# Rescheduling of the rotary tables, the query and key rotary steps and the KV statistics across ScalarE, VectorE and GpSimd

A Trainium2 kernel in raw Bass, reviewed for correctness before it was run.

## The reference

~~~python
import math
import jax, jax.numpy as jnp
from jax import lax
import numpy as np
D_MODEL = 1024
BATCH = 1
SEQ = 256
DEPTH = 2
N_HEADS = 8
QK_NOPE_DIM = 64
QK_ROPE_DIM = 32
V_HEAD_DIM = 64
Q_LORA_RANK = 384
KV_LORA_RANK = 256
ROPE_THETA = 10000.0
Q_BLOCK = 128
CONV_CHANNELS = 512
CONV_WIDTH = 31
POOL_WINDOWS = (2, 4, 8, 16)
POOL_GROUPS = 4
POOL_CHANNELS = 512
POOL_GROUP_DIM = POOL_CHANNELS // POOL_GROUPS
N_BRANCHES = 3
D_FF = -(-8 * D_MODEL // (3 * 256)) * 256
EPS = 1e-6
IN_WIDTHS = (Q_LORA_RANK, KV_LORA_RANK, QK_ROPE_DIM, 2 * CONV_CHANNELS, POOL_CHANNELS, N_BRANCHES * D_MODEL)
D_IN = sum(IN_WIDTHS)
kernel_name = "hybrid_mla_conformer_pool_gated_block"
def rms_norm(x, g):
    x32 = x.astype(jnp.float32)
    y = x32 * lax.rsqrt(jnp.mean(x32 * x32, axis=-1, keepdims=True) + EPS)
    return (y * g.astype(jnp.float32)).astype(x.dtype)
def layer_norm(x, g, b):
    x32 = x.astype(jnp.float32)
    mu = jnp.mean(x32, axis=-1, keepdims=True)
    xc = x32 - mu
    y = xc * lax.rsqrt(jnp.mean(xc * xc, axis=-1, keepdims=True) + EPS)
    return (y * g.astype(jnp.float32) + b.astype(jnp.float32)).astype(x.dtype)
def rope_tables(positions):
    inv_freq = ROPE_THETA ** (-jnp.arange(0, QK_ROPE_DIM, 2, dtype=jnp.float32) / QK_ROPE_DIM)
    ang = positions.astype(jnp.float32)[..., None] * inv_freq
    return jnp.cos(ang), jnp.sin(ang)
def apply_rope(x, cos, sin):
    x32 = x.astype(jnp.float32)
    half = x32.shape[-1] // 2
    x1, x2 = x32[..., :half], x32[..., half:]
    out = jnp.concatenate([x1 * cos - x2 * sin, x2 * cos + x1 * sin], axis=-1)
    return out.astype(x.dtype)
def mla_branch(c_q, c_kv, k_rope_raw, cos, sin, q_norm, w_uq, kv_norm, w_uk, w_uv, w_o):
    B, S, _ = c_q.shape
    q = (rms_norm(c_q, q_norm) @ w_uq).reshape(B, S, N_HEADS, QK_NOPE_DIM + QK_ROPE_DIM)
    q_nope = q[..., :QK_NOPE_DIM]
    q_rope = apply_rope(q[..., QK_NOPE_DIM:], cos[:, :, None, :], sin[:, :, None, :])
    c_kv_n = rms_norm(c_kv, kv_norm)
    k_nope = (c_kv_n @ w_uk).reshape(B, S, N_HEADS, QK_NOPE_DIM)
    v = (c_kv_n @ w_uv).reshape(B, S, N_HEADS, V_HEAD_DIM)
    k_rope = apply_rope(k_rope_raw, cos, sin)
    nb = S // Q_BLOCK
    qn_blocks = q_nope.reshape(B, nb, Q_BLOCK, N_HEADS, QK_NOPE_DIM).transpose(1, 0, 2, 3, 4)
    qr_blocks = q_rope.reshape(B, nb, Q_BLOCK, N_HEADS, QK_ROPE_DIM).transpose(1, 0, 2, 3, 4)
    starts = jnp.arange(nb, dtype=jnp.int32) * Q_BLOCK
    key_idx = jnp.arange(S, dtype=jnp.int32)
    scale = 1.0 / math.sqrt(QK_NOPE_DIM + QK_ROPE_DIM)
    def attend(args):
        qn, qr, start = args
        s = jnp.einsum('bqhd,bkhd->bhqk', qn, k_nope) + jnp.einsum('bqhr,bkr->bhqk', qr, k_rope)
        s = s.astype(jnp.float32) * scale
        q_idx = start + jnp.arange(Q_BLOCK, dtype=jnp.int32)
        causal = key_idx[None, :] <= q_idx[:, None]
        s = jnp.where(causal[None, None], s, -jnp.inf)
        p = jax.nn.softmax(s, axis=-1).astype(v.dtype)
        return jnp.einsum('bhqk,bkhd->bqhd', p, v)
    o = lax.map(attend, (qn_blocks, qr_blocks, starts))
    o = o.transpose(1, 0, 2, 3, 4).reshape(B, S, N_HEADS * V_HEAD_DIM)
    return o @ w_o
def conv_branch(u, conv_w, conv_b, ln_g, ln_b, w_out):
    a, g = jnp.split(u, 2, axis=-1)
    h = a * jax.nn.sigmoid(g)
    h = lax.conv_general_dilated(h, conv_w[:, None, :], window_strides=(1,),
                                 padding=[(CONV_WIDTH - 1, 0)],
                                 dimension_numbers=('NWC', 'WIO', 'NWC'),
                                 feature_group_count=CONV_CHANNELS) + conv_b
    h = jax.nn.silu(layer_norm(h, ln_g, ln_b))
    return h @ w_out
def pool_branch(u, pool_w, pool_scale, w_out):
    B, S, _ = u.shape
    u32 = u.astype(jnp.float32).reshape(B, S, POOL_GROUPS, POOL_GROUP_DIM)
    cs = jnp.cumsum(u32, axis=1)
    t = jnp.arange(S, dtype=jnp.int32)
    outs = []
    for gi, w in enumerate(POOL_WINDOWS):
        c = cs[:, :, gi]
        lag = jnp.pad(c, ((0, 0), (w, 0), (0, 0)))[:, :S]
        count = jnp.minimum(t + 1, w).astype(jnp.float32)[None, :, None]
        outs.append((c - lag) / count)
    pooled = jnp.stack(outs, axis=2)
    d = (pooled - u32).astype(u.dtype)
    m = jnp.einsum('bsgc,gcd->bsgd', d, pool_w).reshape(B, S, POOL_CHANNELS) * pool_scale
    return m @ w_out
def mixer_sublayer(x, cos, sin, norm_pre, w_in, q_norm, w_uq, kv_norm, w_uk, w_uv, w_attn_o,
                   conv_w, conv_b, conv_ln_g, conv_ln_b, w_conv_o, pool_w, pool_scale, w_pool_o,
                   w_mix_o, norm_post):
    B, S, D = x.shape
    h = rms_norm(x, norm_pre)
    z = h @ w_in
    split_at = [int(v) for v in np.cumsum(IN_WIDTHS)[:-1]]
    c_q, c_kv, k_r, u_conv, u_pool, gate_logits = jnp.split(z, split_at, axis=-1)
    y_attn = mla_branch(c_q, c_kv, k_r, cos, sin, q_norm, w_uq, kv_norm, w_uk, w_uv, w_attn_o)
    y_conv = conv_branch(u_conv, conv_w, conv_b, conv_ln_g, conv_ln_b, w_conv_o)
    y_pool = pool_branch(u_pool, pool_w, pool_scale, w_pool_o)
    gates = jax.nn.sigmoid(gate_logits.astype(jnp.float32)).astype(x.dtype).reshape(B, S, N_BRANCHES, D)
    merged = gates[:, :, 0] * y_attn + gates[:, :, 1] * y_conv + gates[:, :, 2] * y_pool
    return rms_norm(merged @ w_mix_o, norm_post)
def ffn_sublayer(x, norm_pre, w_gate, w_up, w_down, norm_post):
    h = rms_norm(x, norm_pre)
    y = (jax.nn.silu(h @ w_gate) * (h @ w_up)) @ w_down
    return rms_norm(y, norm_post)
def setup_inputs(seed: int = 0) -> dict:
    key = jax.random.key(seed)
    ks = jax.random.split(key, 32)
    L, D = DEPTH, D_MODEL
    def dense(k, shape, fan_in):
        return jax.random.normal(k, shape, jnp.float32) * fan_in ** -0.5
    def gain(k, shape):
        return 1.0 + 0.02 * jax.random.normal(k, shape, jnp.float32)
    x = jax.random.normal(ks[0], (BATCH, SEQ, D), jnp.float32)
    offsets = jax.random.randint(ks[1], (BATCH, 1), 0, 4096, dtype=jnp.int32)
    positions = offsets + jnp.arange(SEQ, dtype=jnp.int32)[None, :]
    return {
        "x": x,
        "positions": positions,
        "mix_norm_pre": gain(ks[2], (L, D)),
        "w_in": dense(ks[3], (L, D, D_IN), D),
        "q_norm": gain(ks[4], (L, Q_LORA_RANK)),
        "w_uq": dense(ks[5], (L, Q_LORA_RANK, N_HEADS * (QK_NOPE_DIM + QK_ROPE_DIM)), Q_LORA_RANK),
        "kv_norm": gain(ks[6], (L, KV_LORA_RANK)),
        "w_uk": dense(ks[7], (L, KV_LORA_RANK, N_HEADS * QK_NOPE_DIM), KV_LORA_RANK),
        "w_uv": dense(ks[8], (L, KV_LORA_RANK, N_HEADS * V_HEAD_DIM), KV_LORA_RANK),
        "w_attn_o": dense(ks[9], (L, N_HEADS * V_HEAD_DIM, D), N_HEADS * V_HEAD_DIM),
        "conv_w": dense(ks[10], (L, CONV_WIDTH, CONV_CHANNELS), CONV_WIDTH),
        "conv_b": 0.02 * jax.random.normal(ks[11], (L, CONV_CHANNELS), jnp.float32),
        "conv_ln_g": gain(ks[12], (L, CONV_CHANNELS)),
        "conv_ln_b": 0.02 * jax.random.normal(ks[13], (L, CONV_CHANNELS), jnp.float32),
        "w_conv_o": dense(ks[14], (L, CONV_CHANNELS, D), CONV_CHANNELS),
        "pool_w": dense(ks[15], (L, POOL_GROUPS, POOL_GROUP_DIM, POOL_GROUP_DIM), POOL_GROUP_DIM),
        "pool_scale": 1.0 + 0.1 * jax.random.normal(ks[16], (L, POOL_CHANNELS), jnp.float32),
        "w_pool_o": dense(ks[17], (L, POOL_CHANNELS, D), POOL_CHANNELS),
        "w_mix_o": dense(ks[18], (L, D, D), D),
        "mix_norm_post": gain(ks[19], (L, D)),
        "ffn_norm_pre": gain(ks[20], (L, D)),
        "w_gate": dense(ks[21], (L, D, D_FF), D),
        "w_up": dense(ks[22], (L, D, D_FF), D),
        "w_down": dense(ks[23], (L, D_FF, D), D_FF),
        "ffn_norm_post": gain(ks[24], (L, D)),
    }
def reference(x, positions, mix_norm_pre, w_in, q_norm, w_uq, kv_norm, w_uk, w_uv, w_attn_o,
              conv_w, conv_b, conv_ln_g, conv_ln_b, w_conv_o, pool_w, pool_scale, w_pool_o,
              w_mix_o, mix_norm_post, ffn_norm_pre, w_gate, w_up, w_down, ffn_norm_post):
    cos, sin = rope_tables(positions)
    h = x
    for l in range(DEPTH):
        h = h + mixer_sublayer(h, cos, sin, mix_norm_pre[l], w_in[l], q_norm[l], w_uq[l], kv_norm[l],
                               w_uk[l], w_uv[l], w_attn_o[l], conv_w[l], conv_b[l], conv_ln_g[l],
                               conv_ln_b[l], w_conv_o[l], pool_w[l], pool_scale[l], w_pool_o[l],
                               w_mix_o[l], mix_norm_post[l])
        h = h + ffn_sublayer(h, ffn_norm_pre[l], w_gate[l], w_up[l], w_down[l], ffn_norm_post[l])
    return h
_drawn_inputs = setup_inputs
def setup_inputs(seed=0):
    import zlib
    import numpy as np
    out = dict(_drawn_inputs(seed))
    spreads = {}
    factors = {'q_norm': 8.0,
     'kv_norm': 8.0,
     'conv_ln_g': 12.088,
     'conv_ln_b': 21.094,
     'ffn_norm_post': 3.576,
     'pool_scale': 3.719}
    for name, (base, spread) in spreads.items():
        noise = np.random.default_rng([zlib.crc32(name.encode()), seed]).standard_normal(out[name].shape)
        drawn = base * np.exp(spread * noise) if base else spread * noise
        out[name] = __import__('jax').numpy.asarray(drawn.astype(out[name].dtype))
    for name, factor in factors.items():
        out[name] = (out[name] * factor).astype(out[name].dtype)
    return out
~~~

## The kernel before

This version passed the check below.

Parts that the change does not touch are left out, as marked.

~~~python
from contextlib import ExitStack
import concourse.bass as bass
import numpy as np
from concourse import mybir
F32 = mybir.dt.float32
F32R = mybir.dt.float32r
I32 = mybir.dt.int32
ALU = mybir.AluOpType
ACT = mybir.ActivationFunctionType
AX_X = mybir.AxisListType.X
P = 128
LAYERS, SEQ, D = 2, 256, 1024
TOK = SEQ // P
KD = D // P
HEADS, NOPE, ROPE, VDIM = 8, 64, 32, 64
QK = NOPE + ROPE
HR = ROPE // 2
Q_RANK, KV_RANK = 384, 256
CONV, TAPS = 512, 31
CT = CONV // P
POOL_WINDOWS = (2, 4, 8, 16)
D_FF = 2816
FT = D_FF // P
EPS = 1e-6
SCALE = float(1.0 / np.sqrt(QK))
MASKED = -3.0e38
TWO_PI = 6.283185307179586
PI_BELOW = 3.1415925
ROUND = 12582912.0
TURN = (6.28125, 0.0019350051879882812, 3.01991598196e-07)
WU = 1024
RING = 4
(U_G, U_A, U_CQ, U_CKV, U_Q, U_POOL, U_K, U_V, U_MT, U_GATE, U_POOLO, U_CONVO, U_ATTNO, U_MIX, U_FFN,
 U_LAST, U_DOWN, UNITS) = (0, 4, 8, 12, 16, 19, 23, 24, 25, 26, 50, 54, 58, 62, 70, 110, 114, 136)
CKV_W = KV_RANK + ROPE
FULL_CHUNKS = 5
LAST_W = D_FF - 512 * FULL_CHUNKS
A_G, A_CQ, A_Q, A_K = 0, 1, 2, 3
B_A, B_CKV, B_POOL, B_V = 0, 1, 2, 3
ACC_GATE, ACC_POOLO, ACC_CONVO, ACC_ATTNO, ACC_MIX, ACC_FFN, ACC_LAST, ACC_DOWN, ACC_USES = (
    4, 7, 8, 9, 10, 11, 16, 17, 18)
T_X, T_HC, T_CQ, T_CKV, T_Q, T_MT, T_K, T_P, T_M, T_F, T_H, T_HLAST, T_USES = (
    0, 4, 6, 8, 10, 14, 16, 20, 30, 34, 38, 48, 50)
T_O0, T_O1 = T_P + 4, T_P + 9
M_Q, M_D, M_MEAN, M_VAR, M_S, M_USES = 0, 2, 4, 5, 6, 14
R_X, R_CQ, R_CKV, R_MIX, R_F, R_DOWN, NSTAT = 0, 2, 4, 6, 8, 10, 12
STAT_WIDTH = [D, D, Q_RANK, Q_RANK, KV_RANK, KV_RANK, D, D, D, D, D, D]
C_PRE, C_PREF, C_QN, C_KVN, C_PS, C_CB, C_LG, C_LB, C_CW, NPAR = 0, 8, 16, 19, 21, 25, 29, 33, 37, 161
K_ID, K_FREQ, K_ONE, K_MASK, K_BAND, NCONST = 0, 128, 144, 272, 400, 1936
BANDW = SEQ + P
H_CKV, H_CQ, H_O, H_CONV, H_POOL, H_Q = 3, 0, 0, 5, 9, 13
STEPS = HEADS // 2 * TOK
SHARE = 6
OWN = TAPS - SHARE
DVE_STEPS = 107
LAST_UNIT = (
# ... lines 57 to 60 left out
FULL_COUNT = (15, 16)
def full_count(pair, use):
    return use + 1 - (use > ACC_MIX) - (pair == 0 and use > A_Q)
MISC_FULL = (3, 2)
TP_FULL = (T_USES // 2, T_USES // 2 - 1)
# ... lines 66 to 75 left out
def build(nc, W, par_d, const_d, gain_d, x_d, pos_d, out_d):
    with ExitStack() as ctx:
        def sb(name, shape, dt=F32):
            return ctx.enter_context(nc.sbuf_tensor(name, shape, dt))
        def sem(name):
            return ctx.enter_context(nc.semaphore(name))
# ... lines 82 to 134 left out
        acc = ctx.enter_context(nc.psum_tensor("acc", [P, 4, 512], F32))
        tp = ctx.enter_context(nc.psum_tensor("tp", [P, 2, 512], F32))
        misc = ctx.enter_context(nc.psum_tensor("misc", [P, 2, 512], F32))
# ... lines 138 to 232 left out
        def _(pe):
# ... lines 234 to 240 left out
            with pe.Fori(0, LAYERS) as l:
# ... lines 242 to 247 left out
                def bank_free(b, use):
                    pe.wait_ge(free[b], l * ACC_USES + (use + 1))
                def tok_mm(u, t, kts, width, banks, srcT, first, last):
                    s_hi, s_lo = srcT
# ... lines 252 to 259 left out
                XT, HT = (xT_hi, xT_lo), (hT_hi, hT_lo)
# ... lines 261 to 329 left out
                for t in range(TOK):
                    pe.wait_ge(free[2 + t], l * ACC_USES + (B_A + 2))
                    transposes(T_HC + t, [(hc[:, t, c * P:(c + 1) * P], P) for c in range(CT)])
                def cq_transposes():
                    for t in range(TOK):
                        pe.wait_ge(free[t], l * ACC_USES + (A_CQ + 2))
                        transposes(T_CQ + t, [(cq[:, t, c * P:(c + 1) * P], P) for c in range(3)])
                col_group(U_CKV, 4, 2, CKV_W, 1, B_CKV, XT, before_third=cq_transposes)
                for i in range(3):
                    unit_ready(U_Q + i)
                    for t in range(TOK):
                        if i == 0:
                            stored_T(T_CQ + t)
                            bank_free(t, A_Q)
                            pe.wait_ge(misc_free[t], l * (M_USES // 2) + 1)
                        mm = tok_mm(U_Q + i, t, [i], 384, [acc[:, t, 0:384], misc[:, t, 0:384]], HT, 0, 2)
                        if t == 1:
# ... lines 347 to 349 left out
                for t in range(TOK):
                    pe.wait_ge(free[2 + t], l * ACC_USES + (B_CKV + 2))
                    transposes(T_CKV + t, [(cq[:, t, c * P:(c + 1) * P], P) for c in range(3, 5)])
                col_group(U_POOL, 4, 2, 512, 1, B_POOL, XT)
                def q_transposes(hh):
                    for t in range(TOK):
                        if hh == 0:
                            pe.wait_ge(q_roped, l * TOK + (t + 1))
                        transposes(T_Q + 2 * hh + t, [(q_sb[:, t, h * QK:(h + 1) * QK], QK)
                                                      for h in range(4 * hh, 4 * hh + 4)])
# ... lines 360 to 363 left out
                for t in range(TOK):
                    pe.wait_ge(free[2 + t], l * ACC_USES + (B_POOL + 2))
                pe.wait_ge(band_in, 16)
                for h in range(2):
                    pe.wait_ge(misc_free[h], l * (M_USES // 2) + (M_D // 2 + 1))
                    for g in range(2 * h, 2 * h + 2):
                        band = const[:, K_BAND + g * BANDW:K_BAND + (g + 1) * BANDW]
# ... lines 371 to 379 left out
                for h in range(2):
                    pe.wait_ge(misc_free[h], l * (M_USES // 2) + (M_D // 2 + 2))
                    b = (T_MT + h) % 2
                    pe.wait_ge(tp_free[b], l * (T_USES // 2) + ((T_MT + h) // 2 + 1))
# ... lines 384 to 389 left out
                with pe.Fori(0, 3) as j:
                    for g in range(2):
                        for i in range(4):
                            u = U_GATE + 4 * g + i
                            pe.wait_ge(lo_done, l * UNITS + j * 8 + (RING + u + 1))
                            for t in range(TOK):
                                b = 2 * g + t
                                if i == 0:
                                    pe.wait_ge(free[b], l * ACC_USES + j + (ACC_GATE + 1))
                                mm = tok_mm(u, t, [2 * i, 2 * i + 1], 512, [acc[:, b, :]], XT, 0, KD - 1)
                                if t == 1:
# ... lines 401 to 432 left out
                pe.wait_ge(conv_pool, l * CT + CT)
                pe.wait_ge(misc_free[0], l * (M_USES // 2) + (M_MEAN // 2 + 1))
                for c in range(CT):
                    mm = pe.matmul(misc[:, 0, 0:SEQ], ones, cacc[:, c, :], start=c == 0, stop=c == CT - 1)
# ... lines 437 to 439 left out
                def scores(n):
                    hp, t = n // 2, n % 2
                    keys = (t + 1) * P
                    if n == 0 or n == 4:
                        for k in range(2):
                            stored_T(T_K + n // 2 + k)
                    pe.wait_ge(misc_free[n % 2], l * (M_USES // 2) + ((M_S + n) // 2 + 1))
                    for i in range(2):
                        h = 2 * hp + i
# ... lines 449 to 468 left out
                def o_transposes(n, half):
                    for t in range(TOK):
                        m = 4 * half + 2 + t
                        pe.wait_ge(misc_free[t], l * (M_USES // 2) + ((M_S + m) // 2 + 2))
                    transposes(n, [(o_sb[:, t, c * P:(c + 1) * P], P)
                                   for c in range(2 * half, 2 * half + 2) for t in range(TOK)])
                for n in range(STEPS):
# ... lines 476 to 491 left out
                    if n == 0:
                        pe.wait_ge(sq_summed, l + 1)
                        pe.wait_ge(misc_free[1], l * (M_USES // 2) + (M_VAR // 2 + 1))
                        for t in range(TOK):
                            mm = pe.matmul(misc[:, 1, t:t + 1], cacc_odd[:, t * P:(t + 1) * P], ones[:, 0:1],
# ... lines 497 to 528 left out
                with pe.Fori(0, FULL_CHUNKS - 1) as j:
                    for g in range(2):
                        for i in range(4):
                            u = U_FFN + 8 + 4 * g + i
                            pe.wait_ge(lo_done, l * UNITS + j * 8 + (RING + u + 1))
                            for t in range(TOK):
                                b = 2 * g + t
                                if i == 0:
                                    pe.wait_ge(free[b], l * ACC_USES + j + (ACC_FFN + 2))
                                mm = tok_mm(u, t, [2 * i, 2 * i + 1], 512, [acc[:, b, :]], XT, 0, KD - 1)
                                if t == 1:
# ... lines 540 to 542 left out
                        if g == 0:
                            for t in range(TOK):
                                pe.wait_ge(free[2 + t], l * ACC_USES + j + (ACC_FFN + 2))
                                pe.wait_ge(tp_free[t], l * (T_USES // 2) + j + (T_H // 2 + 1))
                                for c in range(4):
# ... lines 548 to 551 left out
                for t in range(TOK):
                    pe.wait_ge(free[2 + t], l * ACC_USES + (ACC_LAST + 1))
                    transposes(T_HLAST - 2 + t, [(hid[:, t, c * P:(c + 1) * P], P) for c in range(4)])
                col_group(U_LAST + 2, 2, 4, LAST_W, 1, ACC_LAST, XT)
                def down_waits(i):
                    if i == 2:
                        for t in range(TOK):
                            pe.wait_ge(free[2 + t], l * ACC_USES + (ACC_LAST + 2))
                            transposes(T_HLAST + t, [(hid[:, t, c * P:(c + 1) * P], P) for c in range(2)])
                    if i % 4 == 0:
# ... lines 562 to 565 left out
        def _(act):
# ... lines 567 to 569 left out
            with act.Fori(0, LAYERS) as l:
                def hi(u, off=0, width=None, uses=0):
# ... lines 572 to 575 left out
                    act.activation(w_hi[:, s, 0:width], raw[:, s, 0:width], ACT.Copy).then_inc(hi_done, 1)
                def his(first, last):
                    for u in range(first, last):
                        hi(u)
# ... lines 580 to 587 left out
                def stat(n):
                    act.wait_ge(r_done, l * NSTAT + (n + 1))
                    return rstd[:, n:n + 1]
                def square(n, src, scale=1.0):
                    if n:
                        act.wait_ge(ssq_done, l * NSTAT + n)
# ... lines 594 to 600 left out
                def hi_T(n, dst, off=0):
                    act.wait_ge(tp_full[n % 2], l * TP_FULL[n % 2] + off + tp_count(n))
                    w = dst.shape[1] * dst.shape[2]
                    act.activation(dst, tp[0:dst.shape[0], n % 2, 0:w].rearrange("p (a b) -> p a b", a=dst.shape[1]),
                                   ACT.Copy).then_inc(tp_hi, 1)
                def tokens(t):
                    return slice(t * P, (t + 1) * P)
                hi(0)
                for h in range(2):
                    hi_scaled(T_X + h, xT_hi[:, 4 * h:4 * h + 4, tokens(0)])
                his(1, 2)
                act.wait_ge(x_ready[0], l * 4 + 2)
                square(R_X, x[:, 0, :])
                his(2, 4)
                act.wait_ge(x_ready[1], l * 4 + 2)
                square(R_X + 1, x[:, 1, :])
                for h in range(2):
                    hi_scaled(T_X + 2 + h, xT_hi[:, 4 * h:4 * h + 4, tokens(1)])
                his(4, 6)
                bank(0, A_G)
                act.activation(sg[:, 0, :], acc[:, 0, :], ACT.Sigmoid, scale=stat(R_X)).then_inc(free[0], 1)
                his(6, 8)
                bank(1, A_G)
                act.activation(sg[:, 1, :], acc[:, 1, :], ACT.Sigmoid, scale=stat(R_X + 1)).then_inc(free[1], 1)
                his(8, 12)
                his(12, 16)
                for t in range(TOK):
                    bank(t, A_CQ)
                    square(R_CQ + t, acc[:, t, 0:Q_RANK], rstd[:, R_X + t:R_X + t + 1])
                    act.activation(cq[:, t, 0:Q_RANK], acc[:, t, 0:Q_RANK], ACT.Copy,
                                   scale=rstd[:, R_X + t:R_X + t + 1]).then_inc(free[t], 1)
                act.wait_ge(pad_zero, 1)
                for t in range(TOK):
                    n = T_HC + t
                    act.wait_ge(tp_full[n % 2], l * TP_FULL[n % 2] + tp_count(n))
                    act.activation(hcT[:, :, TAPS - 1 + t * P:TAPS - 1 + (t + 1) * P],
                                   tp[:, n % 2, :].rearrange("p (c n) -> p c n", c=CT),
                                   ACT.Copy).then_inc(tp_free[n % 2], 1)
                act.wait_ge(ang_ready, 1)
                act.activation(sin2[:, :, 0:HR], ang[:, 4], ACT.Sin, scale=-1.0)
                act.activation(sin2[:, :, HR:ROPE], ang[:, 4], ACT.Sin)
                act.activation(cos2[:, :, 0:HR], ang[:, 5], ACT.Sin)
                act.activation(cos2[:, :, HR:ROPE], ang[:, 5], ACT.Sin).then_inc(tables, 1)
                his(16, 18)
                for t in range(TOK):
                    hi_scaled(T_CQ + t, hT_hi[:, H_CQ:H_CQ + 3, tokens(t)])
                his(18, 20)
                for t in range(TOK):
                    bank(2 + t, B_CKV)
                    square(R_CKV + t, acc[:, 2 + t, 0:KV_RANK], rstd[:, R_X + t:R_X + t + 1])
                    act.activation(cq[:, t, Q_RANK:Q_RANK + CKV_W], acc[:, 2 + t, 0:CKV_W], ACT.Copy,
                                   scale=rstd[:, R_X + t:R_X + t + 1]).then_inc(free[2 + t], 1)
                his(20, 23)
                act.wait_ge(ssq_done, l * NSTAT + R_MIX)
                for half in range(2):
                    for t in range(TOK):
                        if t == 0:
                            act.wait_ge(misc_full[0], l * MISC_FULL[0] + 1)
                        else:
                            bank(1, A_Q)
                        src, done = ((acc, free), (misc, misc_free))[half]
                        act.activation(q_sb[:, t, 384 * half:384 * (half + 1)], src[:, t, 0:384], ACT.Copy,
                                       scale=stat(R_CQ + t)).then_inc(done[t], 1)
                for t in range(TOK):
                    hi_scaled(T_CKV + t, hT_hi[:, H_CKV:H_CKV + 2, tokens(t)])
                his(23, 27)
                for t in range(TOK):
                    bank(2 + t, B_POOL)
                    act.activation(u_sb[:, t, :], acc[:, 2 + t, :], ACT.Copy,
                                   scale=rstd[:, R_X + t:R_X + t + 1]).then_inc(free[2 + t], 1)
                def hi_q(hh):
                    for t in range(TOK):
                        hi_T(T_Q + 2 * hh + t, hT_hi[0:QK, H_Q + 4 * hh:H_Q + 4 * hh + 4, tokens(t)])
                hi_q(0)
                his(27, 28)
                for t in range(TOK):
                    bank(t, A_K)
                    act.activation(k_sb[:, t, :].rearrange("p (h d) -> p h d", h=HEADS)[:, :, 0:NOPE],
                                   acc[:, t, :].rearrange("p (h d) -> p h d", h=HEADS), ACT.Copy,
                                   scale=stat(R_CKV + t)).then_inc(k_nope, 1)
                    act.wait_ge(k_nope, l * TOK + (t + 1))
                    act.sem_inc(free[t], 1)
                for h in range(2):
                    act.wait_ge(misc_full[h], l * MISC_FULL[h] + (2 - h))
                    act.activation(hT_hi[:, H_CONV + 2 * h:H_CONV + 2 * h + 2, :],
                                   misc[:, h, :].rearrange("p (g n) -> p g n", g=2), ACT.Copy).then_inc(d_hi, 1)
                hi_q(1)
                his(28, 29)
                for t in range(TOK):
                    bank(2 + t, B_V)
                    act.activation(v_sb[:, t, :], acc[:, 2 + t, :], ACT.Copy,
                                   scale=rstd[:, R_CKV + t:R_CKV + t + 1]).then_inc(free[2 + t], 1)
                his(29, 30)
                for h in range(2):
                    hi_scaled(T_MT + h, hT_hi[:, H_POOL + 2 * h:H_POOL + 2 * h + 2, :])
                with act.Fori(0, 3) as j:
                    for g in range(2):
                        for i in range(4):
                            hi(U_GATE + 4 + 4 * g + i, j * 8, WU, j * 2)
                        for t in range(TOK):
                            bank(2 * g + t, ACC_GATE, j)
                            act.activation(gates[:, t, bass.ds(j * D + 512 * g, 512)], acc[:, 2 * g + t, :],
                                           ACT.Sigmoid, scale=rstd[:, R_X + t:R_X + t + 1]
                                           ).then_inc(free[2 * g + t], 1)
                for n in range(4):
# ... lines 706 to 722 left out
                for n in range(STEPS):
# ... lines 724 to 736 left out
                    if n == 1:
                        act.wait_ge(par_ready, l + 1)
                        act.wait_ge(misc_free[1], l * (M_USES // 2) + (M_VAR // 2 + 2))
                        for c in range(CT):
                            act.activation(sq[:, c, :], xc[:, c, :], ACT.Silu, scale=par[:, C_LG + c:C_LG + c + 1],
                                           bias=par[:, C_LB + c:C_LB + c + 1]).then_inc(csilu, 1)
                        act.wait_ge(csilu, l * CT + CT)
                        act.activation(hT_hi[:, H_CONV:H_CONV + CT, :], sq[:, :, :], ACT.Copy).then_inc(conv_hi, 1)
                his(62, 63)
                store_p(STEPS - 1)
# ... lines 747 to 778 left out
                with act.Fori(0, FULL_CHUNKS - 1) as j:
                    for i in range(4):
                        hi(U_FFN + 12 + i, j * 8, WU, j * 2)
                    for t in range(TOK):
                        bank(t, ACC_FFN + 1, j)
                        act.wait_ge(free[2 + t], l * ACC_USES + j + (ACC_FFN + 2))
                        act.activation(sg[:, t, :], acc[:, t, :], ACT.Silu,
                                       scale=rstd[:, R_F + t:R_F + t + 1]).then_inc(free[t], 1)
                    for t in range(TOK):
                        act.wait_ge(tp_full[t], l * TP_FULL[t] + j + tp_count(T_H + t))
# ... lines 789 to 793 left out
                for t in range(TOK):
                    bank(t, ACC_LAST)
                    act.wait_ge(free[2 + t], l * ACC_USES + (ACC_LAST + 1))
                    act.activation(sg[:, t, 0:LAST_W], acc[:, t, 0:LAST_W], ACT.Silu,
                                   scale=rstd[:, R_F + t:R_F + t + 1]).then_inc(free[t], 1)
                for t in range(TOK):
                    hi_T(T_HLAST - 2 + t, hT_hi[:, FT - 6:FT - 2, tokens(t)])
# ... lines 801 to 808 left out
        def _(dve):
# ... lines 810 to 815 left out
            with dve.Fori(0, LAYERS) as l:
# ... lines 817 to 821 left out
                def lo(u, off=0, width=None):
# ... lines 823 to 825 left out
                    dve.tensor_tensor(w_lo[:, s, 0:width], raw[:, s, 0:width], f(w_hi[:, s, 0:width]),
                                      ALU.subtract).then_inc(lo_done, 1)
                def los(first, last):
                    for u in range(first, last):
                        lo(u)
                def tokens(t):
                    return slice(t * P, (t + 1) * P)
                def split3(ap, a):
                    return ap.rearrange("p (a b) -> p a b", a=a)
                def scaled(n, tiles, width, col):
                    if n == T_MT + 1:
                        dve.wait_ge(unit_used, l * UNITS + (RING + U_MT + 1))
# ... lines 838 to 840 left out
                    dve.tensor_tensor(split3(tmp[:, n % 2, 0:tiles * width], tiles),
                                      split3(tp[:, n % 2, 0:tiles * width], tiles), g, ALU.mult
                                      ).then_inc(mul_done, 1)
                def lo_scaled(n, dst, src_hi):
                    dve.wait_ge(tp_hi, l * 40 + hi_count(n))
                    a = dst.shape[1]
# ... lines 847 to 853 left out
                def x_parts(n0, t, col, between=None):
# ... lines 855 to 858 left out
                    for h in range(2):
                        k = slice(4 * h, 4 * h + 4)
                        lo_scaled(n0 + 2 * t + h, xT_lo[:, k, tokens(t)], xT_hi[:, k, tokens(t)])
                def bank(b, use, j=None):
                    pair, t = b // 2, b % 2
# ... lines 864 to 866 left out
                    else:
                        dve.wait_ge(unit_used, l * UNITS + (0 if j is None else j * 8)
                                   + (RING + LAST_UNIT[pair][use] + 1))
                def rope(dst, src, t, heads):
                    n = src.shape[1]
                    c = cos2[:, t, :].unsqueeze(1).to_broadcast((P, n, ROPE))
                    s0 = sin2[:, t, 0:HR].unsqueeze(1).to_broadcast((P, n, HR))
                    s1 = sin2[:, t, HR:ROPE].unsqueeze(1).to_broadcast((P, n, HR))
                    a, b = split3(rope_a[:, 0:n * ROPE], n), split3(rope_b[:, 0:n * ROPE], n)
                    dve.tensor_tensor(a, src, c, ALU.mult)
                    dve.tensor_tensor(b[:, :, 0:HR], src[:, :, HR:ROPE], s0, ALU.mult)
                    step(dve.tensor_tensor(b[:, :, HR:ROPE], src[:, :, 0:HR], s1, ALU.mult))
                    if n < heads:
                        a, b = a.to_broadcast((P, heads, ROPE)), b.to_broadcast((P, heads, ROPE))
                    return dve.tensor_tensor(dst, a, b, ALU.add)
                step(dve.tensor_copy(par[:, :], par2[:, bass.ds(l, 1), :].rearrange("p a n -> p (a n)")))
                dve.sem_inc(par_ready, 1)
                x_parts(T_X, 0, C_PRE, between=0)
                los(1, 4)
                x_parts(T_X, 1, C_PRE)
                los(4, 12)
                for t in range(TOK):
                    bank(2 + t, B_A)
                    dve.wait_ge(free[t], l * ACC_USES + (A_G + 2))
                    dve.wait_ge(r_done, l * NSTAT + (R_X + t + 1))
                    dve.scalar_tensor_tensor(out=hc[:, t, :], in0=acc[:, 2 + t, :], scalar=rstd[:, R_X + t:R_X + t + 1],
                                             in1=sg[:, t, :], op0=ALU.mult, op1=ALU.mult).then_inc(free[2 + t], 1)
                los(12, 18)
                for t in range(TOK):
                    scaled(T_CQ + t, 3, P, C_QN)
                for t in range(TOK):
                    lo_scaled(T_CQ + t, hT_lo[:, H_CQ:H_CQ + 3, tokens(t)], hT_hi[:, H_CQ:H_CQ + 3, tokens(t)])
                los(18, 21)
                dve.wait_ge(tables, l + 1)
                for t in range(TOK):
                    dve.wait_ge(free[2 + t], l * ACC_USES + (B_CKV + 2))
                    k0 = Q_RANK + KV_RANK
                    if t == 1:
                        dve.wait_ge(k_roped, l * TOK + 1)
                    rope(split3(k_sb[:, t, :], HEADS)[:, :, NOPE:QK], cq[:, t, k0:k0 + ROPE].unsqueeze(1), t, HEADS
                         ).then_inc(k_roped, 1)
                los(21, 23)
                for t in range(TOK):
                    scaled(T_CKV + t, 2, P, C_KVN)
                for t in range(TOK):
                    lo_scaled(T_CKV + t, hT_lo[:, H_CKV:H_CKV + 2, tokens(t)], hT_hi[:, H_CKV:H_CKV + 2, tokens(t)])
                los(23, 25)
                for t in range(TOK):
                    dve.wait_ge(free[t], l * ACC_USES + (A_Q + 2))
                    dve.wait_ge(misc_free[t], l * (M_USES // 2) + 2)
                    if t == 1:
                        dve.wait_ge(q_roped, l * TOK + 1)
                    qr = split3(q_sb[:, t, :], HEADS)[:, :, NOPE:QK]
                    rope(qr, qr, t, HEADS).then_inc(q_roped, 1)
                los(25, 27)
                def lo_q(hh):
                    for t in range(TOK):
                        k = slice(H_Q + 4 * hh, H_Q + 4 * hh + 4)
                        lo_T(T_Q + 2 * hh + t, hT_lo[0:QK, k, tokens(t)], hT_hi[0:QK, k, tokens(t)])
                lo_q(0)
                los(27, 28)
                for h in range(2):
                    dve.wait_ge(d_hi, l * 2 + (h + 1))
                    k = slice(H_CONV + 2 * h, H_CONV + 2 * h + 2)
                    dve.tensor_tensor(hT_lo[:, k, :], split3(misc[:, h, :], 2), f(hT_hi[:, k, :]),
                                      ALU.subtract).then_inc(misc_free[h], 1)
                lo_q(1)
                los(28, 30)
                for h in range(2):
                    scaled(T_MT + h, 2, SEQ, C_PS + 2 * h)
                for h in range(2):
                    k = slice(H_POOL + 2 * h, H_POOL + 2 * h + 2)
                    lo_scaled(T_MT + h, hT_lo[:, k, :], hT_hi[:, k, :])
                done0 = steps[0]
                with dve.Fori(0, 3) as j:
                    def tap(k, even, odd):
                        src = hcT[:, bass.ds(j, 1), k:k + SEQ].rearrange("p a n -> p (a n)")
                        w = par[:, bass.ds(j * TAPS + (C_CW + k), 1)]
                        if k == 0:
                            dve.wait_ge(conv_pool, l * CT + j + 1)
                        if k >= 2:
                            dve.wait_ge(dve_step, l * DVE_STEPS + j * (OWN + 1) + (done0 + k - 1))
# ... lines 949 to 965 left out
                for n in range(4):
                    hh, t = n // 2, n % 2
                    k = slice(4 * hh, 4 * hh + 4)
                    if n == 2:
                        los(54, 55)
                        dve.wait_ge(misc_full[0], l * MISC_FULL[0] + 3)
                        dve.tensor_tensor(xc, cacc[:, :, :], misc[:, 0:1, 0:SEQ].to_broadcast((P, CT, SEQ)),
                                          ALU.subtract).then_inc(misc_free[0], 1)
                        dve.wait_ge(misc_free[0], l * (M_USES // 2) + (M_MEAN // 2 + 2))
                        dve.sem_inc(centred, 1)
                    lo_T(T_K + n, xT_lo[0:QK, k, tokens(t)], xT_hi[0:QK, k, tokens(t)])
# ... lines 977 to 981 left out
                def divide(m):
# ... lines 983 to 985 left out
                    dve.tensor_tensor(split3(o_sb[:, t, 2 * hp * VDIM:2 * (hp + 1) * VDIM], 2),
                                      split3(misc[:, m % 2, 0:2 * VDIM], 2),
                                      rinv[:, m % 2, :].unsqueeze(2).to_broadcast((P, 2, VDIM)),
                                      ALU.mult).then_inc(misc_free[m % 2], 1)
                def lo_o(n, half):
                    k = slice(H_O + 2 * half, H_O + 2 * half + 2)
# ... lines 992 to 995 left out
                for n in range(STEPS):
                    if n == 1:
                        dve.wait_ge(spread, l + 1)
                        dve.tensor_tensor(xc, xc, misc[:, 1:2, 0:SEQ].to_broadcast((P, CT, SEQ)),
                                          ALU.mult).then_inc(misc_free[1], 1)
                    if n >= 2:
                        divide(n - 2)
# ... lines 1003 to 1025 left out
                    if n == 2:
                        dve.wait_ge(conv_hi, l + 1)
                        dve.tensor_tensor(hT_lo[:, H_CONV:H_CONV + CT, :], sq[:, :, :],
                                          f(hT_hi[:, H_CONV:H_CONV + CT, :]), ALU.subtract).then_inc(conv_lo, 1)
                    if n == 5:
                        lo_o(T_O0, 0)
# ... lines 1032 to 1037 left out
                def merge(h):
                    for t in range(TOK):
                        gate(0, h, t, ACC_ATTNO).then_inc(free[2 * h + t], 1)
                        dve.wait_ge(free[2 * h + t], l * ACC_USES + (ACC_ATTNO + 2))
                        dve.wait_ge(summed, l * 4 + (2 * h + t + 1))
                        g = gates[:, t, 512 * h:512 * (h + 1)]
# ... lines 1044 to 1055 left out
                def post_norm(n, t, use, which):
# ... lines 1057 to 1063 left out
                    for h in range(2):
                        dve.wait_ge(free[2 * t + h], l * ACC_USES + (use + 2))
                        if h == 1:
                            dve.sem_inc(gain_used, 1)
# ... lines 1068 to 1077 left out
                def hidden(t, use, width, j=None):
                    bank(2 + t, use, j)
                    dve.wait_ge(free[t], l * ACC_USES + (0 if j is None else j) + (use + 2))
                    n = R_F + t
                    dve.wait_ge(r_done, l * NSTAT + (n + 1))
# ... lines 1083 to 1113 left out
        def _(pool):
# ... lines 1115 to 1126 left out
            link(pool.tensor_copy(pos_f[:, :], pos_i[:, :]))
            freq = const[:, K_FREQ:K_FREQ + HR]
            for t in range(TOK):
                link(pool.tensor_scalar(ang[:, 0, t, :], freq, pos_f[:, t:t + 1], None, ALU.mult))
            for which, shift in ((4, 0.0), (5, 0.25)):
                turns, back, part = ang[:, 1], ang[:, 2], ang[:, 3]
                link(pool.tensor_scalar(turns, ang[:, 0], 1.0 / TWO_PI, shift, ALU.mult, ALU.add))
                link(pool.tensor_scalar(turns, turns, ROUND, None, ALU.add))
                link(pool.tensor_scalar(turns, turns, ROUND, None, ALU.subtract))
                src = ang[:, 0]
                for c in TURN:
                    link(pool.tensor_scalar(part, turns, c, None, ALU.mult))
                    link(pool.tensor_tensor(back, src, part, ALU.subtract))
                    src = back
                link(pool.tensor_scalar(back, back, shift * TWO_PI, PI_BELOW, ALU.add, ALU.min))
                link(pool.tensor_scalar(ang[:, which], back, -PI_BELOW, None, ALU.max))
            pool.sem_inc(ang_ready, 1)
            pool.dma_start(const[:, K_BAND:NCONST], const_d[:, K_BAND:NCONST]).then_inc(band_in, 16)
            POOL_STEPS = (CT - 1) * (2 * SHARE - 1) + 2 * TAPS - 1
            with pool.Fori(0, LAYERS) as l:
                def before_scalar():
                    pool.sem_inc(pool_went, 1)
                def norm(n):
                    pool.wait_ge(ssq_done, l * NSTAT + (n + 1))
                    before_scalar()
                    pool.tensor_scalar(mean2[:, n:n + 1], ssq[:, n:n + 1], 1.0 / STAT_WIDTH[n], EPS,
                                       ALU.mult, ALU.add).then_inc(mean_done, 1)
                    pool.wait_ge(mean_done, l * NSTAT + (n + 1))
                    pool.tensor_tensor(rstd[:, n:n + 1], mean2[:, n:n + 1], half[:, :], ALU.pow
                                       ).then_inc(r_done, 1)
                for n in range(R_MIX):
                    norm(n)
                for t in range(TOK):
                    pool.wait_ge(tp_free[(T_HC + t) % 2], l * (T_USES // 2) + ((T_HC + t) // 2 + 2))
                pool.wait_ge(par_ready, l + 1)
                before_scalar()
                done = 1
                def chained(ins, done):
                    ins.then_inc(pool_step, 1)
                    pool.wait_ge(pool_step, l * POOL_STEPS + done)
                for c in range(CT):
                    first = OWN if c < CT - 1 else 0
                    for k in range(first, TAPS):
                        src = hcT[:, c, k:k + SEQ]
                        w = par[:, C_CW + c * TAPS + k:C_CW + c * TAPS + k + 1]
                        if k == first:
                            done += 1
                            chained(pool.tensor_scalar(cacc[:, c, :], src, w, par[:, C_CB + c:C_CB + c + 1],
                                                       ALU.mult, ALU.add), done)
                        else:
                            done += 2
                            chained(pool.tensor_scalar(cprod[:, :], src, w, None, ALU.mult), done - 1)
                            chained(pool.tensor_tensor(cacc[:, c, :], cacc[:, c, :], cprod[:, :], ALU.add), done)
                        before_scalar()
                    pool.sem_inc(conv_pool, 1)
                assert done == POOL_STEPS + 1
                pool.wait_ge(var_in, l + 1)
                pool.tensor_tensor(crstd[:, :], cvar[:, :], half[:, :].to_broadcast((P, TOK)), ALU.pow
                                   ).then_inc(cstd, 1)
                for h in range(2):
                    for t in range(TOK):
                        b = 2 * h + t
                        pool.wait_ge(free[b], l * ACC_USES + (ACC_CONVO + 2))
                        s = gates[:, t, 2 * D + 512 * h:2 * D + 512 * (h + 1)]
                        pool.tensor_tensor(s, s, gates[:, t, D + 512 * h:D + 512 * (h + 1)], ALU.add
                                           ).then_inc(summed, 1)
                for n in range(R_MIX, NSTAT):
                    norm(n)
def unit_width(u):
    if U_CQ <= u < U_CKV:
        return 2 * Q_RANK
    if U_CKV <= u < U_Q:
        return 2 * CKV_W
    if U_Q <= u < U_POOL:
        return HEADS * QK
    return 512 if u == U_MT else WU
def weight_stream(a):
    out = np.zeros((LAYERS, UNITS, P, WU), np.float32)
    def put(u0, w, per):
        L, K, n = w.shape
        t = w.reshape(L, K // (P * per), per, P, n).transpose(0, 1, 3, 2, 4)
        out[:, u0:u0 + K // (P * per), :, 0:per * n] = t.reshape(L, K // (P * per), P, per * n)
    w = a["w_in"]
    edges = np.cumsum([0, Q_RANK, KV_RANK + ROPE, CONV, CONV, 512, 3 * D])
    c_q, c_kv, conv_a, conv_g, pool, gate = (w[:, :, edges[i]:edges[i + 1]] for i in range(6))
    put(U_G, conv_g, 2)
# ... lines 1213 to 1256 left out
def kernel(**inputs):
# ... lines 1258 to 1269 left out
    args = [nc.dram_tensor(name, v.shape, mybir.dt.from_np(v.dtype), kind="ExternalInput").ap()
            for name, v in arrays.items()]
    out = nc.dram_tensor("out_rows", (SEQ, D), F32, kind="ExternalOutput").ap()
# ... lines 1273 to 1276 left out
~~~

## The change

The change takes work that is not needed yet off the early path of each layer. ScalarE computes the sine and cosine tables after the KV transposes and unit 23. VectorE prepares the KV operand first, then rotates the queries that the PE wants soonest, and rotates the keys last. GpSimd starts its share of the convolution after four norms and computes the two KV norms after the first channel tile, still ahead of their use for K and V.

~~~diff
--- before.py
+++ after.py
@@ -635,13 +635,8 @@
                     act.wait_ge(tp_full[n % 2], l * TP_FULL[n % 2] + tp_count(n))
                     act.activation(hcT[:, :, TAPS - 1 + t * P:TAPS - 1 + (t + 1) * P],
                                    tp[:, n % 2, :].rearrange("p (c n) -> p c n", c=CT),
                                    ACT.Copy).then_inc(tp_free[n % 2], 1)
-                act.wait_ge(ang_ready, 1)
-                act.activation(sin2[:, :, 0:HR], ang[:, 4], ACT.Sin, scale=-1.0)
-                act.activation(sin2[:, :, HR:ROPE], ang[:, 4], ACT.Sin)
-                act.activation(cos2[:, :, 0:HR], ang[:, 5], ACT.Sin)
-                act.activation(cos2[:, :, HR:ROPE], ang[:, 5], ACT.Sin).then_inc(tables, 1)
                 his(16, 18)
                 for t in range(TOK):
                     hi_scaled(T_CQ + t, hT_hi[:, H_CQ:H_CQ + 3, tokens(t)])
                 his(18, 20)
@@ -662,9 +657,15 @@
                         act.activation(q_sb[:, t, 384 * half:384 * (half + 1)], src[:, t, 0:384], ACT.Copy,
                                        scale=stat(R_CQ + t)).then_inc(done[t], 1)
                 for t in range(TOK):
                     hi_scaled(T_CKV + t, hT_hi[:, H_CKV:H_CKV + 2, tokens(t)])
-                his(23, 27)
+                his(23, 24)
+                act.wait_ge(ang_ready, 1)
+                act.activation(sin2[:, :, 0:HR], ang[:, 4], ACT.Sin, scale=-1.0)
+                act.activation(sin2[:, :, HR:ROPE], ang[:, 4], ACT.Sin)
+                act.activation(cos2[:, :, 0:HR], ang[:, 5], ACT.Sin)
+                act.activation(cos2[:, :, HR:ROPE], ang[:, 5], ACT.Sin).then_inc(tables, 1)
+                his(24, 27)
                 for t in range(TOK):
                     bank(2 + t, B_POOL)
                     act.activation(u_sb[:, t, :], acc[:, 2 + t, :], ACT.Copy,
                                    scale=rstd[:, R_X + t:R_X + t + 1]).then_inc(free[2 + t], 1)
@@ -895,31 +896,31 @@
                 for t in range(TOK):
                     scaled(T_CQ + t, 3, P, C_QN)
                 for t in range(TOK):
                     lo_scaled(T_CQ + t, hT_lo[:, H_CQ:H_CQ + 3, tokens(t)], hT_hi[:, H_CQ:H_CQ + 3, tokens(t)])
-                los(18, 21)
+                los(18, 23)
+                for t in range(TOK):
+                    scaled(T_CKV + t, 2, P, C_KVN)
+                for t in range(TOK):
+                    lo_scaled(T_CKV + t, hT_lo[:, H_CKV:H_CKV + 2, tokens(t)], hT_hi[:, H_CKV:H_CKV + 2, tokens(t)])
+                los(23, 25)
                 dve.wait_ge(tables, l + 1)
+                for t in range(TOK):
+                    dve.wait_ge(free[t], l * ACC_USES + (A_Q + 2))
+                    dve.wait_ge(misc_free[t], l * (M_USES // 2) + 2)
+                    if t == 1:
+                        dve.wait_ge(q_roped, l * TOK + 1)
+                    qr = split3(q_sb[:, t, :], HEADS)[:, :, NOPE:QK]
+                    rope(qr, qr, t, HEADS).then_inc(q_roped, 1)
+                los(25, 26)
                 for t in range(TOK):
                     dve.wait_ge(free[2 + t], l * ACC_USES + (B_CKV + 2))
                     k0 = Q_RANK + KV_RANK
                     if t == 1:
                         dve.wait_ge(k_roped, l * TOK + 1)
                     rope(split3(k_sb[:, t, :], HEADS)[:, :, NOPE:QK], cq[:, t, k0:k0 + ROPE].unsqueeze(1), t, HEADS
                          ).then_inc(k_roped, 1)
-                los(21, 23)
-                for t in range(TOK):
-                    scaled(T_CKV + t, 2, P, C_KVN)
-                for t in range(TOK):
-                    lo_scaled(T_CKV + t, hT_lo[:, H_CKV:H_CKV + 2, tokens(t)], hT_hi[:, H_CKV:H_CKV + 2, tokens(t)])
-                los(23, 25)
-                for t in range(TOK):
-                    dve.wait_ge(free[t], l * ACC_USES + (A_Q + 2))
-                    dve.wait_ge(misc_free[t], l * (M_USES // 2) + 2)
-                    if t == 1:
-                        dve.wait_ge(q_roped, l * TOK + 1)
-                    qr = split3(q_sb[:, t, :], HEADS)[:, :, NOPE:QK]
-                    rope(qr, qr, t, HEADS).then_inc(q_roped, 1)
-                los(25, 27)
+                los(26, 27)
                 def lo_q(hh):
                     for t in range(TOK):
                         k = slice(H_Q + 4 * hh, H_Q + 4 * hh + 4)
                         lo_T(T_Q + 2 * hh + t, hT_lo[0:QK, k, tokens(t)], hT_hi[0:QK, k, tokens(t)])
@@ -1153,9 +1154,9 @@
                                        ALU.mult, ALU.add).then_inc(mean_done, 1)
                     pool.wait_ge(mean_done, l * NSTAT + (n + 1))
                     pool.tensor_tensor(rstd[:, n:n + 1], mean2[:, n:n + 1], half[:, :], ALU.pow
                                        ).then_inc(r_done, 1)
-                for n in range(R_MIX):
+                for n in range(R_CKV):
                     norm(n)
                 for t in range(TOK):
                     pool.wait_ge(tp_free[(T_HC + t) % 2], l * (T_USES // 2) + ((T_HC + t) // 2 + 2))
                 pool.wait_ge(par_ready, l + 1)
@@ -1178,8 +1179,11 @@
                             chained(pool.tensor_scalar(cprod[:, :], src, w, None, ALU.mult), done - 1)
                             chained(pool.tensor_tensor(cacc[:, c, :], cacc[:, c, :], cprod[:, :], ALU.add), done)
                         before_scalar()
                     pool.sem_inc(conv_pool, 1)
+                    if c == 0:
+                        norm(R_CKV)
+                        norm(R_CKV + 1)
                 assert done == POOL_STEPS + 1
                 pool.wait_ge(var_in, l + 1)
                 pool.tensor_tensor(crstd[:, :], cvar[:, :], half[:, :].to_broadcast((P, TOK)), ALU.pow
                                    ).then_inc(cstd, 1)
~~~

## The check

The check is the build for the chip, then a run in the instruction-level simulator with its race detector on. The run must end, and the outputs must be finite and agree with the reference within bounds. The ways it can end:

A. it passes
B. a data race: two accesses to the same memory (SBUF, PSUM or DRAM) that nothing orders, a PSUM bank conflict among them
C. a semaphore race: a wait that different increments can meet, or an increment or clear that is not ordered with a wait and can change what the wait sees
D. deadlock or hang: instructions wait on each other for ever, whether the build finds the cycle, the simulator stops, or the run times out
E. NaN or inf turns up in an output or on the way
F. wrong values: finite, but they differ from the reference by more than the check allows
G. a read of memory that was never written or still holds another tile's data, or an access out of bounds
H. the build refuses the kernel: no space, an operand or instruction that the hardware rules do not allow, or a check of the builder such as low-precision accumulation
I. the chip stops the program with an error

## The review, before the run

**Deadlock.** ScalarE reaches the Sin block after `his(23, 24)`, and its only new wait there is `ang_ready`, raised once before the layer loop. VectorE reaches `dve.wait_ge(tables, l + 1)` after `los(23, 25)`. That needs hi(24), which ScalarE issues after Sin without waiting for any rope. Units 23 and 24 need PE use of units 19 and 20 (RING = 4), and the PE's visible path to the U_POOL matmuls does not wait on `q_roped` or `k_roped`. The key transposes (T_K = 16) come after T_MT = 14, so a later `k_roped` should close no cycle.

**GpSimd norms.** Program order of `r_done` is still 0 to 5, then R_MIX onward. ScalarE's `stat(R_CQ + t)` needs 3 and 4, both raised before the convolution. `stat(R_CKV + t)` needs 5 and 6, raised after tile 0, which takes 1 + 5·2 = 11 chained instructions. `norm(R_CKV)` waits for `ssq_done`, whose ScalarE producer does not depend on the convolution. `POOL_STEPS` is unaffected, because norm counts on `mean_done` and `r_done`. `conv_pool` still rises once per tile.

**Counts on VectorE.** The relative orders of `lo_done`, `mul_done` and `tp_hi` are unchanged. Four ropes still give four `step` increments, so `done0` and `DVE_STEPS` hold.

**tmp.** The ropes no longer stand between `lo_scaled(T_CQ + t)` and `scaled(T_CKV + t)`. The PE takes `stored_T(T_CQ + t)` before its KV transposes, so the transposed data that `scaled` needs should order the reuse.

**Tables, q_sb, cq.** `tables` precedes both ropes. The query rope keeps its waits on `free[t]` and `misc_free[t]`. The key rope keeps its wait on `free[2 + t]`. The tables are rewritten one layer later, after much cross-engine traffic.

**rope_a and rope_b: least trust.** Every rope uses the same scratch. It writes a and b, waits through `step`, and issues a final add that reads both. `step` covers only the three writes. The final add is covered by whoever waits on `q_roped` or `k_roped`. Both loops have such a wait for t == 1. The outputs for the two t are disjoint, so that wait can only protect the scratch: the next rope's writes against the last add's reads on the same engine.

The old order was k0, k1, then `los`, `scaled(T_CKV)`, `lo_scaled(T_CKV)`, `los`, q0. There `lo_scaled` waited for `tp_hi`. ScalarE raises that after consuming the product of `scaled`, which completes behind k1's add. So k1 to q0 was ordered without an explicit wait.

The new order is q0, q1, `los(25, 26)`, k0. For t = 0 the key loop waits only on `free[2] >= l * ACC_USES + 3`, which ScalarE raised long before. lo(25) needs hi(25), raw slot 1 refilled after lo(21), and PE use of unit 21, a pool unit. None of these follows q1's add. VectorE never waits for `q_roped >= l * TOK + 2` before k0.

k0 therefore writes `rope_a[:, 0:32]` and `rope_b[:, 0:32]` while q1's add, which reads columns 0 to 255 of both, has no semaphore edge to those writes. `step` inside k0 comes after the writes.

VectorE is an in-order queue, so the numbers would probably still be right. The code elsewhere orders same-engine hazards explicitly: the t == 1 waits here, and GpSimd's wait after each add before `cprod` is rewritten. This suggests that the detector reports an unordered same-engine write after read. What could save the version is a detector that accepts it, or an ordering wait in the omitted lines of `lo`.

**Numerics and memory.** No formula, shape or dtype changes, and every moved read still follows its producer. Aliases among the omitted allocations remain a small unknown.

Chances: A 25%, B 65%, C 2%, D 4%, E 0.5%, F 1.5%, G 1%, H 0.5%, I 0.5%.

Forecast: B.

## The result

The version failed with a data race.

~~~text
RaceCondition: Single-core race (core 0)
WRITE(rope_a) without proper synchronization with prior op READ(rope_a) which is DVE instruction #53, but this WRITE is only synchronized with DVE instructions through #52.
Prior Instruction I-3935 : DVE TensorTensor wait:S[dve_step]>=R[DVE_tmp_3932] out=[dt.float32@qk_set+832:[[3072, 128], [96, 8], [1, 32]]] in=[dt.float32@rope_a_set:[[256, 128], [1, 256]], dt.float32@rope_b_set:[[256, 128], [1, 256]]] op=AluOpType.add  update:S[q_roped]++1
Current Instruction I-3943 : DVE TensorTensor wait:S[free2]>=R[DVE_tmp_3940] out=[dt.float32@rope_a_set:[[256, 128], [1, 32]]] in=[dt.float32@cq_set+640:[[1344, 128], [1, 32]], dt.float32@cos2_set:[[64, 128], [1, 32]]] op=AluOpType.mult 
~~~

## The repair

A later version passed the same check. Against the failing version:

~~~diff
--- before.py
+++ after.py
@@ -909,19 +909,21 @@
                     dve.wait_ge(misc_free[t], l * (M_USES // 2) + 2)
                     if t == 1:
                         dve.wait_ge(q_roped, l * TOK + 1)
                     qr = split3(q_sb[:, t, :], HEADS)[:, :, NOPE:QK]
                     rope(qr, qr, t, HEADS).then_inc(q_roped, 1)
                 los(25, 26)
                 for t in range(TOK):
                     dve.wait_ge(free[2 + t], l * ACC_USES + (B_CKV + 2))
                     k0 = Q_RANK + KV_RANK
-                    if t == 1:
+                    if t == 0:
+                        dve.wait_ge(q_roped, l * TOK + 2)
+                    else:
                         dve.wait_ge(k_roped, l * TOK + 1)
                     rope(split3(k_sb[:, t, :], HEADS)[:, :, NOPE:QK], cq[:, t, k0:k0 + ROPE].unsqueeze(1), t, HEADS
                          ).then_inc(k_roped, 1)
                 los(26, 27)
                 def lo_q(hh):
                     for t in range(TOK):
                         k = slice(H_Q + 4 * hh, H_Q + 4 * hh + 4)
                         lo_T(T_Q + 2 * hh + t, hT_lo[0:QK, k, tokens(t)], hT_hi[0:QK, k, tokens(t)])
                 lo_q(0)
~~~

## Why

**The fault.** All four rotary steps of a layer use the scratch `rope_a` and `rope_b`. `rope` writes both, waits through `step`, and ends in an add that reads both: `return dve.tensor_tensor(dst, a, b, ALU.add)`. The `step` wait orders the scratch writes before that add. It does not order the add before the next step's writes. That needs a wait on the add's own increment, `q_roped` or `k_roped`, or on an increment that follows the add's completion, or an explicit drain.

The change moved the key steps behind the query steps. VectorE now runs q0, q1, `los(25, 26)`, k0, k1. Inside each pair the wait at `t == 1` covers the reuse. Between the pairs nothing does. For k0 the loop gives only `dve.wait_ge(free[2 + t], l * ACC_USES + (B_CKV + 2))`, which ScalarE meets when it copies the KV columns, independently of q1's add.

**The message, read field by field.** The prior instruction updates `q_roped` and writes at offset 832. That is 768 + 64, the rotary part of the second token tile's row of 8 · 96 queries, so it is q1's final add. It reads 256 columns of each scratch buffer, which is 8 heads times 32.

The current instruction reads `cq` at offset 640, which is 384 + 256 in token tile 0, and writes 32 columns of `rope_a`. Its wait is on `free2`. It is the first multiply of k0.

The tool says this write is ordered only through DVE instruction #52, while the add is #53. The add's own wait on `dve_step` fits that: the last write of q1's scratch was waited for, and the add after it was not. `lo(25)` stands between them in the queue, but no wait shown makes VectorE observe an increment that follows the add.

**Why the old order passed.** There k0 and k1 came first, and `scaled(T_CKV + t)` and `lo_scaled` stood between k1 and q0. `lo_scaled` begins with `dve.wait_ge(tp_hi, l * 40 + hi_count(n))`. If ScalarE's `hi_scaled` waits for the product that `scaled` signals with `mul_done`, that wait lies behind k1's add, and it ordered the reuse as a side effect. The body of `hi_scaled` is left out, so this chain is inferred. The tool's phrase "through #52" suggests that an observed completion also covers earlier instructions of the engine.

**The repair.** The line that cures the fault is `dve.wait_ge(q_roped, l * TOK + 2)` under `if t == 0:`. With TOK = 2, `q_roped` rises by two per layer, so the threshold is 2 in the first layer and 4 in the second. Each is reached only when that layer's q1 add completes. The wait cannot block for ever, because q1 precedes it in the same queue.

The same wait covers `rope_b`, which that add also reads and which k0 overwrites next. The `else:` only keeps the old `k_roped` wait for `t == 1`. The diff contains nothing else. It adds a true completion edge and does not hide the accesses from the checker.

The later version keeps the moved Sin block and the delayed `norm(R_CKV)` calls, and it passes. Those parts are therefore not the cause.

**Not settled.** The printed output holds one report, so it does not show whether the `rope_b` write would also have been flagged, or whether the failing version's numbers would have been right.

## On a chip

Harm on a chip is not shown and looks unlikely: both accesses are on VectorE's in-order queue, and `lo(25)`, a whole elementwise instruction, stands in that queue between the add and the overwriting multiply. The Trainium skill's page "VectorE: DVE Perf Modes" measures stale data for a read after a write with no wait and says that one intervening VectorE instruction removes it. It measures no write after a read through scratch like this one.

## The review in hindsight

The forecast was right, and it named the pair that the tool reported. The deciding step was to ask what the `t == 1` waits protect: "The outputs for the two t are disjoint, so that wait can only protect the scratch". That showed the code ordering same-engine reuse explicitly, and led to the boundary between the two loops, where k0 had only the `free[2]` wait. Checking that nothing shown makes `lo(25)` depend on q1's add closed the last visible way out; the omitted lines of `lo` stayed open, as the review said.

One real flaw is small. The account of the old order states as fact that ScalarE raises `tp_hi` "after consuming the product of `scaled`", although the body of `hi_scaled` is left out. The old version's pass is consistent with it, but the review should have marked it as an inference.

## What to carry to other kernels

When steps that share scratch are reordered, list every adjacent pair in the new order. For each pair, find the wait that covers the last read of the earlier step before the first write of the later one. A wait between the passes of each loop does not by itself cover the boundary between two loops, and the old order may have been protected only by unrelated work that stood in between. The race detector in this run demands such an edge even when both instructions are on the same engine, and a wait on the last reader's own increment supplies it.
